# Splitting the cached-key page loads between the sync and gpsimd DMA queues

A Trainium2 kernel in raw Bass, reviewed for correctness before it was run.

## The reference

~~~python
import functools
import jax, jax.numpy as jnp
from jax import lax
import numpy as np
D_MODEL = 2048
BATCH = 1
SEQ = 256
DEPTH = 1
DEC_BATCH = 8
DEC_SEQ = 4
PAST_LEN = 2048
PAGE_SIZE = 128
N_META = 16
ATTN_WIDTH = D_MODEL // 2
N_HEADS = 8
HEAD_DIM = ATTN_WIDTH // N_HEADS
N_KV_HEADS = 4
ROT_DIM = HEAD_DIM // 4
N_IDX_HEADS = 8
IDX_DIM = 64
IDX_ROT_DIM = IDX_DIM // 4
TOPK_MAX = 256
POOL_WIDTH = D_MODEL - ATTN_WIDTH
POOL_WINDOWS = (2, 4, 8, 16)
POOL_GROUP = POOL_WIDTH // len(POOL_WINDOWS)
POOL_CTX = max(POOL_WINDOWS) - 1
MIX_WIDTH = ATTN_WIDTH + POOL_WIDTH
D_FF = 5632
CONV_WIDTH = 3
ROPE_THETA = 500000.0
Q_BLOCK = 128
LN_EPS = 1e-5
DEEPNORM_ALPHA = (2.0 * DEPTH) ** 0.25
DEEPNORM_BETA = (8.0 * DEPTH) ** -0.25
IN_SIZES = (N_HEADS * HEAD_DIM, N_KV_HEADS * HEAD_DIM, N_KV_HEADS * HEAD_DIM,
            N_IDX_HEADS * IDX_DIM, IDX_DIM, N_IDX_HEADS, POOL_WIDTH)
IN_WIDTH = sum(IN_SIZES)
IN_OFFSETS = tuple(int(o) for o in np.cumsum(IN_SIZES)[:-1])
kernel_name = "hymba_dsa_pool_convffn_deepnorm_step"
def layer_norm(x, g, b):
    xf = x.astype(jnp.float32)
    mu = jnp.mean(xf, axis=-1, keepdims=True)
    var = jnp.mean(jnp.square(xf - mu), axis=-1, keepdims=True)
    y = (xf - mu) * lax.rsqrt(var + LN_EPS) * g.astype(jnp.float32) + b.astype(jnp.float32)
    return y.astype(x.dtype)
def rope_partial(x, pos, rot_dim):
    half = rot_dim // 2
    inv_freq = ROPE_THETA ** (-jnp.arange(half, dtype=jnp.float32) / half)
    ang = pos.astype(jnp.float32)[:, None] * inv_freq[None, :]
    cos = jnp.cos(ang)[:, None, :]
    sin = jnp.sin(ang)[:, None, :]
    xr = x[..., :rot_dim].astype(jnp.float32)
    x1, x2 = xr[..., :half], xr[..., half:]
    rot = jnp.concatenate([x1 * cos - x2 * sin, x2 * cos + x1 * sin], axis=-1).astype(x.dtype)
    return jnp.concatenate([rot, x[..., rot_dim:]], axis=-1)
def split_proj(x, w_in):
    h = jnp.einsum('btd,de->bte', x, w_in)
    B, T, _ = h.shape
    q, k, v, iq, ik, iw, p = jnp.split(h, IN_OFFSETS, axis=-1)
    return (q.reshape(B, T, N_HEADS, HEAD_DIM), k.reshape(B, T, N_KV_HEADS, HEAD_DIM),
            v.reshape(B, T, N_KV_HEADS, HEAD_DIM), iq.reshape(B, T, N_IDX_HEADS, IDX_DIM),
            ik, iw, p)
def index_scores(iq, iw, ik):
    s = jnp.einsum('bqhd,bsd->bqhs', iq, ik).astype(jnp.float32) * (IDX_DIM ** -0.5)
    w = iw.astype(jnp.float32) * (N_IDX_HEADS ** -0.5)
    return jnp.einsum('bqhs,bqh->bqs', jax.nn.relu(s), w)
def gather_rows(rows, idx):
    return jax.vmap(lambda r, i: r[i])(rows, idx)
def sparse_attend(q, k_sel, v_sel, valid):
    B, Q, H, Dh = q.shape
    kvh = k_sel.shape[3]
    qg = q.reshape(B, Q, kvh, H // kvh, Dh)
    s = jnp.einsum('bqgrd,bqkgd->bqgrk', qg, k_sel).astype(jnp.float32) * (Dh ** -0.5)
    s = jnp.where(valid[:, :, None, None, :], s, -jnp.inf)
    p = jax.nn.softmax(s, axis=-1).astype(v_sel.dtype)
    o = jnp.einsum('bqgrk,bqkgd->bqgrd', p, v_sel)
    return o.reshape(B, Q, H * Dh)
def prompt_attention(q, k, v, iq, ik, iw, topk):
    B, T = q.shape[:2]
    nb = -(-T // Q_BLOCK)
    pad = nb * Q_BLOCK - T
    key_pos = jnp.arange(T)
    def to_blocks(a):
        a = jnp.pad(a, [(0, 0), (0, pad)] + [(0, 0)] * (a.ndim - 2))
        return a.reshape((B, nb, Q_BLOCK) + a.shape[2:]).swapaxes(0, 1)
    def one_block(args):
        qb, iqb, iwb, pb = args
        score = index_scores(iqb, iwb, ik)
        score = jnp.where(key_pos[None, None, :] <= pb[None, :, None], score, -jnp.inf)
        _, idx = lax.top_k(score, topk)
        valid = idx <= pb[None, :, None]
        return sparse_attend(qb, gather_rows(k, idx), gather_rows(v, idx), valid)
    blocks_pos = jnp.arange(nb * Q_BLOCK).reshape(nb, Q_BLOCK)
    out = lax.map(one_block, (to_blocks(q), to_blocks(iq), to_blocks(iw), blocks_pos))
    return out.swapaxes(0, 1).reshape(B, nb * Q_BLOCK, -1)[:, :T]
def sample_attention(q, k, v, iq, ik, iw, pos, cache_k, cache_v, cache_idx_k, page_table, topk):
    DB, Q = q.shape[:2]
    past_ik = cache_idx_k[page_table].reshape(DB, PAST_LEN, IDX_DIM)
    ik_all = jnp.concatenate([past_ik, ik.astype(past_ik.dtype)], axis=1)
    key_pos = jnp.arange(PAST_LEN + Q)
    score = index_scores(iq, iw, ik_all)
    score = jnp.where(key_pos[None, None, :] <= pos[None, :, None], score, -jnp.inf)
    _, idx = lax.top_k(score, topk)
    valid = idx <= pos[None, :, None]
    in_past = idx < PAST_LEN
    ip = jnp.minimum(idx, PAST_LEN - 1)
    phys = jax.vmap(lambda pt, pg: pt[pg])(page_table, ip // PAGE_SIZE)
    off = ip % PAGE_SIZE
    inew = jnp.clip(idx - PAST_LEN, 0, Q - 1)
    sel = in_past[..., None, None]
    k_sel = jnp.where(sel, cache_k[phys, off], gather_rows(k, inew).astype(cache_k.dtype))
    v_sel = jnp.where(sel, cache_v[phys, off], gather_rows(v, inew).astype(cache_v.dtype))
    return sparse_attend(q.astype(k_sel.dtype), k_sel, v_sel, valid)
def multiscale_pool(p_ext, pos):
    Q = pos.shape[0]
    n_ctx = p_ext.shape[1] - Q
    B, _, C = p_ext.shape
    cs = jnp.concatenate([jnp.zeros((B, 1, C), jnp.float32),
                          jnp.cumsum(p_ext.astype(jnp.float32), axis=1)], axis=1)
    hi = cs[:, n_ctx + 1:]
    x_self = p_ext[:, n_ctx:].astype(jnp.float32)
    outs = []
    for g, w in enumerate(POOL_WINDOWS):
        c0, c1 = g * POOL_GROUP, (g + 1) * POOL_GROUP
        lo = cs[:, n_ctx + 1 - w: n_ctx + 1 - w + Q, c0:c1]
        cnt = jnp.minimum(w, pos + 1).astype(jnp.float32)[None, :, None]
        outs.append((hi[:, :, c0:c1] - lo) / cnt - x_self[:, :, c0:c1])
    return jnp.concatenate(outs, axis=-1).astype(p_ext.dtype)
def conv_ffn(x, u_prefix, w_up, conv_w, conv_b, w_down):
    u = jnp.einsum('btd,de->bte', x, w_up)
    u_ext = jnp.concatenate([u_prefix.astype(u.dtype), u], axis=1)
    Q = u.shape[1]
    c = conv_b
    for j in range(CONV_WIDTH):
        c = c + conv_w[j] * u_ext[:, j:j + Q]
    gate, val = jnp.split(c, 2, axis=-1)
    h = jax.nn.silu(gate) * val
    return jnp.einsum('btf,fd->btd', h, w_down), u_ext[:, -(CONV_WIDTH - 1):]
def trunk_layer(x, pos, pool_prefix, conv_prefix, attend, w_in, w_pool, pool_scale, w_out,
                ln1_g, ln1_b, w_up, conv_w, conv_b, w_down, ln2_g, ln2_b):
    q, k, v, iq, ik, iw, p = split_proj(x, w_in)
    q = rope_partial(q, pos, ROT_DIM)
    k = rope_partial(k, pos, ROT_DIM)
    iq = rope_partial(iq, pos, IDX_ROT_DIM)
    ik = rope_partial(ik[:, :, None, :], pos, IDX_ROT_DIM)[:, :, 0]
    a = attend(q, k, v, iq, ik, iw).astype(x.dtype)
    p_ext = jnp.concatenate([pool_prefix.astype(p.dtype), p], axis=1)
    pooled = multiscale_pool(p_ext, pos)
    B, Q, _ = pooled.shape
    m = jnp.einsum('bqgc,gce->bqge', pooled.reshape(B, Q, len(POOL_WINDOWS), POOL_GROUP),
                   w_pool).reshape(B, Q, POOL_WIDTH) * pool_scale
    mix = jnp.einsum('bqm,md->bqd', jnp.concatenate([a, m], axis=-1), w_out)
    x = layer_norm(DEEPNORM_ALPHA * x + mix, ln1_g, ln1_b)
    f, conv_state = conv_ffn(x, conv_prefix, w_up, conv_w, conv_b, w_down)
    x = layer_norm(DEEPNORM_ALPHA * x + f, ln2_g, ln2_b)
    return x, k, v, ik, p_ext[:, -POOL_CTX:], conv_state
def setup_inputs(seed: int = 0) -> dict:
    key = jax.random.key(seed)
    ks = jax.random.split(key, 24)
    n_pages = PAST_LEN // PAGE_SIZE
    n_used = DEC_BATCH * n_pages
    n_phys = n_used + max(1, n_used // 4)
    nrm = jax.random.normal
    f32 = jnp.float32
    page_table = jax.random.permutation(ks[0], n_phys)[:n_used].reshape(DEC_BATCH, n_pages).astype(jnp.int32)
    return {
        "x_prompt": nrm(ks[1], (BATCH, SEQ, D_MODEL), f32),
        "x_sample": nrm(ks[2], (DEC_BATCH, DEC_SEQ, D_MODEL), f32),
        "cache_k": nrm(ks[3], (DEPTH, n_phys, PAGE_SIZE, N_KV_HEADS, HEAD_DIM), f32),
        "cache_v": nrm(ks[4], (DEPTH, n_phys, PAGE_SIZE, N_KV_HEADS, HEAD_DIM), f32),
        "cache_idx_k": nrm(ks[5], (DEPTH, n_phys, PAGE_SIZE, IDX_DIM), f32),
        "state_pool": nrm(ks[6], (DEPTH, DEC_BATCH, POOL_CTX, POOL_WIDTH), f32),
        "state_conv": nrm(ks[7], (DEPTH, DEC_BATCH, CONV_WIDTH - 1, 2 * D_FF), f32),
        "page_table": page_table,
        "meta_tokens": nrm(ks[8], (N_META, D_MODEL), f32),
        "w_in": nrm(ks[9], (DEPTH, D_MODEL, IN_WIDTH), f32) * D_MODEL ** -0.5,
        "w_pool": nrm(ks[10], (DEPTH, len(POOL_WINDOWS), POOL_GROUP, POOL_GROUP), f32) * POOL_GROUP ** -0.5,
        "pool_scale": 1.0 + 0.02 * nrm(ks[11], (DEPTH, POOL_WIDTH), f32),
        "w_out": nrm(ks[12], (DEPTH, MIX_WIDTH, D_MODEL), f32) * (MIX_WIDTH ** -0.5) * DEEPNORM_BETA,
        "ln1_g": 1.0 + 0.02 * nrm(ks[13], (DEPTH, D_MODEL), f32),
        "ln1_b": 0.01 * nrm(ks[14], (DEPTH, D_MODEL), f32),
        "w_up": nrm(ks[15], (DEPTH, D_MODEL, 2 * D_FF), f32) * D_MODEL ** -0.5,
        "conv_w": nrm(ks[16], (DEPTH, CONV_WIDTH, 2 * D_FF), f32) * CONV_WIDTH ** -0.5,
        "conv_b": 0.01 * nrm(ks[17], (DEPTH, 2 * D_FF), f32),
        "w_down": nrm(ks[18], (DEPTH, D_FF, D_MODEL), f32) * (D_FF ** -0.5) * DEEPNORM_BETA,
        "ln2_g": 1.0 + 0.02 * nrm(ks[19], (DEPTH, D_MODEL), f32),
        "ln2_b": 0.01 * nrm(ks[20], (DEPTH, D_MODEL), f32),
    }
def reference(x_prompt, x_sample, cache_k, cache_v, cache_idx_k, state_pool, state_conv, page_table,
              meta_tokens, w_in, w_pool, pool_scale, w_out, ln1_g, ln1_b, w_up, conv_w, conv_b,
              w_down, ln2_g, ln2_b):
    B, S, D = x_prompt.shape
    DB, QS, _ = x_sample.shape
    T = N_META + S
    xp = jnp.concatenate([jnp.broadcast_to(meta_tokens.astype(x_prompt.dtype)[None], (B, N_META, D)),
                          x_prompt], axis=1)
    xs = x_sample
    pos_p = jnp.arange(T)
    pos_s = PAST_LEN + jnp.arange(QS)
    topk_p = min(TOPK_MAX, S // 4)
    topk_s = min(TOPK_MAX, (PAST_LEN + QS) // 4)
    kp_l, vp_l, ikp_l, poolp_l, convp_l = [], [], [], [], []
    ks_l, vs_l, iks_l, pools_l, convs_l = [], [], [], [], []
    for l in range(DEPTH):
        lw = (w_in[l], w_pool[l], pool_scale[l], w_out[l], ln1_g[l], ln1_b[l],
              w_up[l], conv_w[l], conv_b[l], w_down[l], ln2_g[l], ln2_b[l])
        attend_p = functools.partial(prompt_attention, topk=topk_p)
        attend_s = functools.partial(sample_attention, pos=pos_s, cache_k=cache_k[l], cache_v=cache_v[l],
                                     cache_idx_k=cache_idx_k[l], page_table=page_table, topk=topk_s)
        xp, kp, vp, ikp, poolp, convp = trunk_layer(
            xp, pos_p, jnp.zeros((B, POOL_CTX, POOL_WIDTH), xp.dtype),
            jnp.zeros((B, CONV_WIDTH - 1, 2 * D_FF), xp.dtype), attend_p, *lw)
        xs, ks_, vs_, iks, pools, convs = trunk_layer(
            xs, pos_s, state_pool[l], state_conv[l], attend_s, *lw)
        kp_l.append(kp); vp_l.append(vp); ikp_l.append(ikp); poolp_l.append(poolp); convp_l.append(convp)
        ks_l.append(ks_); vs_l.append(vs_); iks_l.append(iks); pools_l.append(pools); convs_l.append(convs)
    y_prompt = xp[:, N_META:]
    return (y_prompt, xs,
            jnp.stack(kp_l), jnp.stack(vp_l), jnp.stack(ikp_l), jnp.stack(poolp_l), jnp.stack(convp_l),
            jnp.stack(ks_l), jnp.stack(vs_l), jnp.stack(iks_l), jnp.stack(pools_l), jnp.stack(convs_l))
_drawn_inputs = setup_inputs
def setup_inputs(seed=0):
    import zlib
    import numpy as np
    out = dict(_drawn_inputs(seed))
    spreads = {}
    factors = {'pool_scale': 23.284,
     'ln1_b': 5.338,
     'conv_b': 8.0,
     'ln2_g': 8.421,
     'ln2_b': 16.681,
     'cache_k': 5.223,
     'cache_v': 4.117,
     'cache_idx_k': 4.386}
    for name, (base, spread) in spreads.items():
        noise = np.random.default_rng([zlib.crc32(name.encode()), seed]).standard_normal(out[name].shape)
        drawn = base * np.exp(spread * noise) if base else spread * noise
        out[name] = __import__('jax').numpy.asarray(drawn.astype(out[name].dtype))
    for name, factor in factors.items():
        out[name] = (out[name] * factor).astype(out[name].dtype)
    return out
~~~

## The kernel before

This version passed the check below.

Parts that the change does not touch are left out, as marked.

~~~python
import numpy as np
import concourse.bass as bass
from concourse import mybir
from contextlib import ExitStack
D = 2048
META, SEQ, DB, DQ = 16, 256, 8, 4
TP = META + SEQ
TS = DB * DQ
T = TP + TS
NH, KVH, HD = 8, 4, 128
IH, ID = 8, 64
PAST, PAGE = 2048, 128
NPG = PAST // PAGE
NPAGES = DB * NPG
NPHYS = NPAGES + NPAGES // 4
TOPK_P = min(256, SEQ // 4)
TOPK_S = min(256, (PAST + DQ) // 4)
PW, WINS = 1024, (2, 4, 8, 16)
CTX = 15
DFF = 5632
THETA = 500000.0
EPS = 1e-5
ALPHA = 2.0 ** 0.25
SCALE = HD ** -0.5
NEG = float(np.finfo(np.float32).min)
FAR = 1.0e30
KB = D // 128
FB = DFF // 128
CK, CW = 2, 512
RING = 3
IKW = ID + IH
IQ0, IK0, Q0 = 0, 8, 10
KS, PS, VS = 26, 34, 50
MO, AO = 58, 74
NOUT = 4
UP0, NUP = 90, DFF // 256
DN0, NDN = UP0 + 8 * NUP, 4
DNC = FB // CK
END = DN0 + DNC * NDN
SL_IQ, SL_Q, SL_K, SL_P, SL_V, SL_M, SL_A, SL_UP = 0, 1, 3, 4, 6, 7, 11, 15
SL_DN = SL_UP + NUP
M0 = META - 2
NQ = T - M0
NY = T - META
PT = TP - M0
KR, VR, VP = 16, 16, 6
NSTEP, UNIT = 8, 4
SEG = 544
NSEG = 4 * SEG
P_EXT = CTX + TP + DB * (CTX + DQ)
PS0 = CTX + TP
P_OUT = PS0 - CTX
U_EXT = PT + DB * (2 + DQ) + 4
UO = PT + DB * (2 + DQ) - 2
PQ = ((14, 50, 64, 0), (64, 104, 168, 64), (168, 104, 272, 232))
TURN = ((58, (0, 1)), (59, (2, 3)), (60, (4, 5)), (61, (6, 7)), (62, ()))
FILL = {0: (63, (8,)), 1: (None, (9,)), 2: (64, (10,)), 3: (None, (11,)), 4: (None, (12,)), 5: (None, (13,)),
# ... lines 58 to 60 left out
CENTRE = (range(1, KB), tuple(k for k in range(1, KB) if k not in (2, 5, 8, 11, 14)))
SUMS = {(2, 0): 0, (2, 3): 1, (3, 2): 2}
# ... lines 63 to 75 left out
def layer(nc, xT, w_iq, w_ik, w_in, w_out, w_up, w_down, kT_cache, v_cache, ik_cache, pages,
# ... lines 77 to 80 left out
    ALU, ACT, AX = mybir.AluOpType, mybir.ActivationFunctionType, mybir.AxisListType
# ... lines 82 to 189 left out
    with ExitStack() as ctx:
        G = ctx.enter_context(nc.psum_tensor("G", [128, 4, 512], f32))
        A = ctx.enter_context(nc.psum_tensor("A", [128, 4, 512], f32))
        def sem(name):
            return ctx.enter_context(nc.semaphore(name))
# ... lines 195 to 229 left out
        shift_mm, shift_kept, shifted, prepared = sem("shift_mm"), sem("shift_kept"), sem("shifted"), sem("prepared")
        squared, part_mm, part_a, part_b, total_mm = sem("squared"), sem("part_mm"), sem("part_a"), sem("part_b"), sem("total_mm")
        mean_kept, var_done, sd_done, rstd_kept, rstd_mm = (
            sem("mean_kept"), sem("var_done"), sem("sd_done"), sem("rstd_kept"), sem("rstd_mm"))
        centred, scaled, normed, x1_hi, x1_lo = (
            sem("centred"), sem("scaled"), sem("normed"), sem("x1_hi"), sem("x1_lo"))
        state_put, ctx_put, tail_put, conv_a, conv_v, silu_done, gated_done = (
            sem("state_put"), sem("ctx_put"), sem("tail_put"), sem("conv_a"), sem("conv_v"), sem("silu_done"), sem("gated_done"))
        h_high, h_split, residual = sem("h_high"), sem("h_split"), sem("residual")
        dve_own, act_own = sem("dve_own"), sem("act_own")
        block = ctx.enter_context(nc.Block())
        def wait_tile(eng, s, j, last):
            if j < 3:
                eng.wait_ge(tile_done, 3 * s + j + 1)
            else:
                eng.wait_ge(chunk_used, last + 1)
        def samples(ap, width, lo, n):
            return ap.rearrange("p (b w) -> p b w", w=width)[:, :, lo:lo + n]
        def page_numbers(engine, first):
            return nc.values_load_multi_w_load_instructions(pt_sb[0:1, first:first + UNIT], engines=[engine],
                                                            min_val=0, max_val=NPHYS - 1)[1]
        def load_index_group(eng, kind, b, j):
            for i, r in enumerate(page_numbers(kind, NPG * b + 8 * j + 4)):
                eng.dma_start(ik_b[64 * j:64 * j + 64, b, i, :],
                              ik_cache[bass.ds(r, 1)].rearrange("a p n -> p (a n)")).then_inc(ik_in[1], 16)
        def load_key_unit(eng, kind, u):
            if u == 0:
                eng.wait_ge(x_low, 8)
            if 1 <= u < 4:
                eng.wait_ge(s_sum, 2)
                eng.wait_ge(wsel_kept, 2)
                eng.wait_ge(iq_roped, 4)
                eng.wait_ge(ik_roped, 1)
            if u >= 4:
                eng.wait_ge(k_used, u - 3)
            for i, r in enumerate(page_numbers(kind, key_page(UNIT * u))):
                eng.dma_start(k_ring[:, UNIT * (u % 4) + i, :],
                              kT_cache[bass.ds(r, 1)].rearrange("a p n -> p (a n)")).then_inc(k_in[u % 4], 16)
        def value_slot(u, i):
            if u < 2:
                return k_ring[:, KR // 2 + UNIT * u + i, :]
            slot = UNIT * ((u - 2) % 4) + i
            return v_ring_p[:, slot, :] if slot < VP else v_ring_x[:, slot - VP, :]
        def value_landed(u):
            return v_first[u] if u < 2 else v_in[(u - 2) % 4]
        def load_value_unit(eng, kind, u):
            if u < 2:
                eng.wait_ge(k_used, 31 + u)
            if u in (2, 3):
                eng.wait_ge(windowed, 8)
                eng.wait_ge(p_out, 16)
            if 3 <= u < 6:
                eng.wait_ge(chunk_used, MO)
            if u >= 6:
                eng.wait_ge(v_used, u - 3)
            for i, r in enumerate(page_numbers(kind, UNIT * u)):
                eng.dma_start(value_slot(u, i),
                              v_cache[bass.ds(r, 1)].rearrange("a p n -> p (a n)")).then_inc(value_landed(u), 16)
        def weight_chunk(n):
            if n < IK0:
                return w_iq[:, n]
            if n < Q0:
                return w_ik[:, n - IK0]
            if n < MO:
                s, c = (n - Q0) // 8, (n - Q0) % 8
                return w_in[(0, 1, 2, 4, 5, 3)[s], :, c]
            if n < AO:
                return w_out[(n - MO) // 4, :, 4 + (n - MO) % 4]
            if n < UP0:
                return w_out[(n - AO) // 4, :, (n - AO) % 4]
            if n < DN0:
                return w_up[(n - UP0) // 8, :, (n - UP0) % 8]
            return w_down[(n - DN0) // DNC, :, (n - DN0) % DNC]
        @block.sync
        def _(sp):
            def load_chunk(n):
                if n >= RING:
                    sp.wait_ge(lo_done, n - RING + 1)
                if n < RING or n >= MO:
                    sp.dma_start(raw[:, slot_of(n), :], weight_chunk(n)).then_inc(raw_in[slot_of(n)], 16)
            def load_x(c):
                sp.dma_start(x_raw[:, CK * c:CK * c + CK, :].rearrange("p k t -> p (k t)"),
                             xT[:, CK * T * c:CK * T * (c + 1)]).then_inc(x_in[c], 16)
            SPE = mybir.EngineType.SP
            sp.dma_start(x_raw[:, 0, :], xT[:, 0:T]).then_inc(half_in[0], 16)
            sp.dma_start(raw[:, 0, 0:CW], w_iq[:, 0, 0:CW]).then_inc(half_in[1], 16)
            sp.dma_start(x_raw[:, 1, :], xT[:, T:2 * T]).then_inc(x_in[0], 16)
            sp.dma_start(raw[:, 0, CW:2 * CW], w_iq[:, 0, CW:2 * CW]).then_inc(raw_in[0], 16)
            sp.dma_start(pt_sb[:], pages).then_inc(pages_in, 16)
            load_x(1)
            load_chunk(1)
            load_x(2)
            load_chunk(2)
            load_x(3)
            groups = [(b, j) for b in range(1, DB) for j in range(2)]
            for n in range(RING, KS + RING):
                load_chunk(n)
                if n < 7:
                    load_x(n + 1)
                if n == 7:
                    sp.wait_ge(pages_in, 16)
                if 7 <= n < 21:
                    b, j = groups.pop(0)
                    load_index_group(sp, SPE, b, j)
                if n == 20:
                    for dst, src in ((ln1_sb[:], ln1), (ln2_sb[:], ln2), (psc[:], pool_scale), (cnt[:], count_c)):
                        sp.dma_start(dst, src).then_inc(late_in, 16)
                    sp.dma_start(p_state[:], pool_ctx[:, :, PS0:P_EXT]).then_inc(ctx_in, 16)
                    sp.wait_ge(ik_twice, 1)
                    sp.dma_start(ikT_out, ik_d[0:ID, :]).then_inc(rows_out, 16)
            load_key_unit(sp, SPE, 0)
            sp.wait_ge(s_raw, 8)
            sp.dma_start(wp_sb[:], w_pool).then_inc(pool_in, 16)
            for i in range(32):
                load_chunk(KS + RING + i)
                if i < 3:
                    load_key_unit(sp, SPE, i + 1)
                for u in units_after(i - 1):
                    if u + 4 < 32:
                        load_key_unit(sp, SPE, u + 4)
                if i == 18:
                    sp.wait_ge(k_roped, KVH)
                    sp.dma_start(kT_out, k_t[:]).then_inc(rows_out, 16)
                if i == 25:
                    sp.wait_ge(g_free, 4 * (SL_P + 2))
                    sp.dma_start(pT_out, p_ext[:, :, P_OUT:P_EXT]).then_inc(p_out, 16)
                if i == 29:
                    load_value_unit(sp, SPE, 0)
                if i == 31:
                    load_value_unit(sp, SPE, 2)
            load_value_unit(sp, SPE, 4)
            load_chunk(61)
            sp.wait_ge(g_free, 4 * (SL_V + 1))
            sp.dma_start(vT_out, v_t[:]).then_inc(v_out, 16)
            for f, units in TURN:
                if f > 58:
                    load_chunk(f + RING)
                for u in units:
                    if u > 1:
                        if u % 2 == 0:
                            load_value_unit(sp, SPE, u + 4)
            for i in range(3 * NH):
                f, units = FILL[i]
                if f is not None:
                    load_chunk(f + RING)
                for u in units:
                    if u + 4 < 32 and u % 2 == 0:
                        load_value_unit(sp, SPE, u + 4)
            for n in range(75, UP0 + RING):
                load_chunk(n)
                if n == 75:
                    sp.wait_ge(v_used, 32)
                    sp.wait_ge(on_done, 2)
                if n < 79:
                    k = 4 * (n - 75)
                    sp.dma_start(x_b[:, k:k + 4, :].rearrange("p k t -> p (k t)"),
                                 xT[:, k * T:(k + 4) * T]).then_inc(x_again[n - 75], 16)
            for n in range(UP0 + RING, UP0 + 10):
                load_chunk(n)
            sp.wait_ge(x1_lo, KB)
            sp.wait_ge(rows_out, 16 * 2)
            sp.wait_ge(p_out, 16)
            sp.wait_ge(v_out, 16)
            sp.dma_start(cp_sb[:], conv_p).then_inc(conv_in, 16)
            sp.dma_start(c_state[:], conv_ctx).then_inc(conv_in, 16)
            for n in range(UP0 + 10, DN0 + 8):
                load_chunk(n)
            sp.wait_ge(tail_put, 2 * NUP)
            sp.dma_start(cT_out, c_state[:]).then_inc(rows_out, 16)
            for n in range(DN0 + 8, END):
                load_chunk(n)
            for k in range(0, KB, 2):
                sp.wait_ge(normed, KB + k + 2)
                sp.dma_start(yT[:, k:k + 2, META:T], z2[:, k:k + 2, :]).then_inc(rows_out, 16)
            sp.wait_ge(rows_out, 16 * (3 + KB // 2))
        @block.tensor
        def _(pe):
            def three(out, hi, lo, xh, xl, start, stop):
                pe.matmul(out, hi, xh, start=start, stop=False)
                pe.matmul(out, hi, xl, start=False, stop=False)
                return pe.matmul(out, lo, xh, start=False, stop=stop)
            def chunk(n, s, k0, first, last, rhs, width, between=None):
                c = slot_of(n)
                pe.wait_ge(lo_done, n + 1)
                for j in range(4):
                    if k0 == first and s:
                        pe.wait_ge(g_free, 4 * (s - 1) + j + 1)
                    for k in range(k0, k0 + CK):
                        o = CW * (k - k0) + 128 * j
                        xh, xl = rhs(k)
                        mm = three(G[:, j, 0:width], w_hi[:, c, o:o + 128], w_lo[:, c, o:o + 128], xh, xl,
                                   k == first, k == last)
                    if j == 3:
                        mm.then_inc(chunk_used, 1)
                    elif k0 + CK - 1 == last:
                        mm.then_inc(tile_done, 1)
                    if j == 2 and between is not None:
                        between()
            def chunk_by_block(n, s, k0, first, rhs, width, ready):
                c = slot_of(n)
                for k in range(k0, k0 + CK):
                    ready(k)
                    for j in range(4):
                        if k == first and s:
                            pe.wait_ge(g_free, 4 * (s - 1) + j + 1)
                        o = CW * (k - k0) + 128 * j
                        xh, xl = rhs(k)
                        mm = three(G[:, j, 0:width], w_hi[:, c, o:o + 128], w_lo[:, c, o:o + 128], xh, xl,
                                   k == first, False)
                mm.then_inc(chunk_used, 1)
            def x_all(k):
                return x_hi[:, k, :], x_lo[:, k, :]
            def x_late(k):
                return x_hi[:, k, M0:T], x_lo[:, k, M0:T]
            def mix_parts(k):
                return (a_hi[:, k, M0:T], a_lo[:, k, M0:T]) if k < 8 else (m_hi[:, k - 8, M0:T], m_lo[:, k - 8, M0:T])
            def h_parts(k):
                return h_hi[:, k], h_lo[:, k]
            pe.wait_ge(preset, 1)
            for k in range(14):
                pe.matmul(A[:, 3, 0:128], ones[:], ones[:], start=True, stop=True)
            def first_blocks(k):
                pe.wait_ge((half_x_lo, x_low)[k], 1)
                pe.wait_ge((half_w_lo, lo_done)[k], 1)
            chunk_by_block(0, SL_IQ, 0, 0, x_late, NQ, first_blocks)
            for c in range(1, 8):
                pe.wait_ge(x_low, c + 1)
                chunk(c, SL_IQ, CK * c, 0, KB - 1, x_late, NQ)
            for c in range(2):
                pe.wait_ge(lo_done, IK0 + c + 1)
                for k in range(8):
                    r = slot_of(IK0 + c)
                    hi, lo = w_hi[:, r, IKW * k:IKW * k + IKW], w_lo[:, r, IKW * k:IKW * k + IKW]
                    mm = three(A[0:IKW, 0, 0:T], hi, lo, *x_all(8 * c + k), c + k == 0, c == 1 and k == 7)
                mm.then_inc(chunk_used, 1)
            for c in range(8):
# ... lines 466 to 537 left out
            def sample_scores(w):
# ... lines 539 to 544 left out
                if w == 4:
                    pe.wait_ge(p_relu, IH)
                if step >= 2 and u == 0:
                    pe.wait_ge(qk_kept, step - 1)
                pe.wait_ge(k_in[w % 4], 16 * UNIT * (w // 4 + 1))
# ... lines 550 to 632 left out
            def prompt_scores(n):
                if n % 2 == 0 and n:
                    pe.wait_ge(pa_lo, n)
                for t0, rows, keys, col in PQ:
# ... lines 637 to 700 left out
            def sample_apply(w):
                b, u = w // 4, w % 4
                if u == 0 and b:
                    pe.wait_ge(o_kept, b)
                pe.wait_ge((pt_act, pt_dve)[u % 2], 2 * (b // 4) + u // 2 + 1)
# ... lines 706 to 755 left out
                if f is not None:
                    m_chunk(f)
                for w in done:
                    sample_gather(w // 4)
                for w in units:
                    sample_apply(w)
            for p in range(NH // 2):
                for h in range(2):
                    prompt_scores(2 * p + h)
                    fill(6 * p + 2 * h)
                    prompt_turn(2 * p + h)
                    fill(6 * p + 2 * h + 1)
                prompt_apply(p)
                fill(6 * p + 4)
                fill(6 * p + 5)
            m_chunk(72)
            pe.wait_ge(mix_kept, 2)
            pe.wait_ge(o_kept, DB)
            for g in range(2):
                mm = pe.transpose(A[:, 2, 128 * g:128 * g + 128], o_mix[:, g, :], ident[:])
            mm.then_inc(sa_t, 1)
            m_chunk(73)
            pe.wait_ge(pa_lo, NH)
            pe.wait_ge(sa_lo, 1)
            def shift_sum(z, last_slab, round_):
                pe.wait_ge(g_free, 4 * (last_slab + 1))
                pe.matmul(A[:, 0, 0:z.shape[2]], ones[:], z[:, 0, :], start=True, stop=True).then_inc(shift_mm, 1)
            def sums(z, tmp, g, slab, round_):
                n = z.shape[2]
                if g == 0:
                    pe.wait_ge(shifted, 4 * round_ + 4)
                    if round_:
                        pe.wait_ge(total_mm, 2)
                for q in range(4):
                    if g:
                        pe.wait_ge(g_free, 4 * (slab + g) + q + 1)
                    mm = pe.matmul(A[32 * q:32 * q + 32, 1, 0:n], ones[:, 0:32], z[:, 4 * g + q, :], start=g == 0, stop=g == 3)
                mm.then_inc(part_mm, 1)
                for q in range(4):
                    pe.wait_ge(squared, KB * round_ + 4 * g + q + 1)
                    mm = pe.matmul(A[32 * q:32 * q + 32, 2, 0:n], ones[:, 0:32], tmp[:, 5 + q, :], start=g == 0, stop=g == 3)
                mm.then_inc(part_mm, 1)
            def warm(count):
                for _ in range(count):
                    pe.matmul(G[:, 0, 0:128], ones[:], ones[:], start=True, stop=True)
            def totals(tmp, n, round_):
                for a in range(2):
                    pe.wait_ge((part_a, part_b)[a], round_ + 1)
                    for i, t0 in enumerate((0, 128, n - 128)):
                        mm = pe.matmul(A[:, 0, 4 * a + i:4 * a + i + 1], tmp[:, 3 + a, t0:t0 + 128], ones[:, 0:1],
                                       start=True, stop=True)
                mm.then_inc(total_mm, 1)
                pe.matmul(A[:, 3, 0:n], ones[:], tmp[:, 3, :], start=True, stop=True).then_inc(total_mm, 1)
                warm(2)
                pe.wait_ge(rstd_kept, round_ + 1)
                for i, t0 in enumerate((0, 128, 256)):
                    m = min(128, n - t0)
                    mm = pe.matmul(A[:, 1, t0:t0 + m], ln_s[:, 6 + i:7 + i].to_broadcast([128, 128]), ident[:, 128 - m:128],
                                   start=True, stop=True)
                mm.then_inc(rstd_mm, 1)
            z1q = z1[:, :, M0:T]
            for s in range(NOUT):
                for c in range(4):
                    chunk(AO + 4 * s + c, SL_A + s, CK * c, 0, 7, mix_parts, NQ)
                    if s == 1 and c == 1:
                        shift_sum(z1q, SL_A, 0)
                    if (s, c) in SUMS:
                        sums(z1q, ln_a, SUMS[s, c], SL_A, 0)
            sums(z1q, ln_a, 3, SL_A, 0)
            totals(ln_a, NQ, 0)
            warm(6)
            for i in range(NUP):
                for c in range(8):
                    n = UP0 + 8 * i + c
                    if i == 0 and c < 7:
                        pe.wait_ge(lo_done, n + 1)
                        chunk_by_block(n, SL_UP, CK * c, 0, x_late, NQ, lambda k: pe.wait_ge(x1_lo, k + 1))
                        continue
                    if i == 0:
                        pe.wait_ge(x1_lo, CK * c + CK)
                    chunk(n, SL_UP + i, CK * c, 0, KB - 1, x_late, NQ)
            for s in range(NDN):
                for c in range(DNC):
                    if s == 0 and c == 0:
                        pe.wait_ge(h_split, 2 * NUP - 2)
                    if s == 0 and c == (2 * NUP - 2) // CK:
                        pe.wait_ge(h_split, 2 * NUP)
                    chunk(DN0 + DNC * s + c, SL_DN + s, CK * c, 0, FB - 1, h_parts, NY)
                    if s == 1 and c == 2:
                        shift_sum(z2, SL_DN, 1)
                    if s == 1 and c == 16:
                        sums(z2, ln_b, 0, SL_DN, 1)
                    if s == 2 and c == 8:
                        sums(z2, ln_b, 1, SL_DN, 1)
                    if s == 3 and c == 8:
                        sums(z2, ln_b, 2, SL_DN, 1)
            sums(z2, ln_b, 3, SL_DN, 1)
            totals(ln_b, NY, 1)
        @block.gpsimd
        def _(pool):
            PL = mybir.EngineType.Pool
            pool.memset(ones[:], 1.0).then_inc(preset, 1)
            pool.memset(tiny[:], EPS).then_inc(preset, 1)
            pool.memset(sc[:], NEG).then_inc(preset, 1)
            pool.memset(cand[:], 2.0).then_inc(preset, 1)
            pool.memset(tally[:].bitcast(f32), 0.0).then_inc(preset, 1)
            pool.memset(q_pad[:], 0.0).then_inc(preset, 1)
            pool.memset(p_score[:, 0:64], 0.0).then_inc(preset, 1)
            pool.wait_ge(pages_in, 16)
            pool.wait_ge(x_high, 2)
            for g, b in [(0, b) for b in range(DB)] + [(1, 0)]:
                for j in range(2):
                    for i, r in enumerate(page_numbers(PL, NPG * b + 8 * j + 4 * g)):
                        pool.dma_start((ik_a, ik_b)[g][64 * j:64 * j + 64, b, i, :],
                                       ik_cache[bass.ds(r, 1)].rearrange("a p n -> p (a n)")).then_inc(ik_in[2 * g], 16)
            pool.wait_ge(p_acc, IH)
            pool.wait_ge(preset, 7)
            for i, (t0, n, keys, col) in enumerate(PQ):
                view = p_score[0:n, col:col + keys]
                pool.affine_select(out=view, in_=view, pattern=[[-1, keys]], compare_op=ALU.is_ge,
                                   fill=NEG if i else -FAR, base=t0, channel_multiplier=1).then_inc(p_causal, 1)
            pool.wait_ge(ctx_in, 16)
            pool.wait_ge(p_raw, IH)
            pool.wait_ge(iq_packed, 4)
            pool.memset(p_ext[:, :, 0:CTX], 0.0).then_inc(state_put, 1)
            pool.tensor_copy(p_ext[:, :, PS0:P_EXT].rearrange("p m (b w) -> p m b w", w=CTX + DQ)[:, :, :, 0:CTX],
                             p_state[:].rearrange("p m (b w) -> p m b w", w=CTX + DQ)[:, :, :, 0:CTX]).then_inc(state_put, 1)
            for u in range(1, 32, 2):
                load_value_unit(pool, PL, u)
            def centre(z, tmp, blocks, round_):
                pool.wait_ge(mean_kept, round_ + 1)
                for k in blocks:
                    pool.tensor_tensor(z[:, k], z[:, k], tmp[:, 0], ALU.subtract).then_inc(centred, 1)
            centre(z1[:, :, M0:T], ln_a, CENTRE[0], 0)
            pool.wait_ge(x1_lo, KB)
            pool.wait_ge(rows_out, 32)
            pool.wait_ge(v_out, 16)
            pool.wait_ge(p_out, 16)
            for i in range(NUP):
                for a in range(2):
                    if i:
                        pool.wait_ge(conv_v, i * 4)
                    pool.wait_ge(conv_in, 32)
                    src = c_state[:, 2 * i + FB * a:2 * i + FB * a + 2, 0:16].rearrange("p j (b w) -> p j b w", w=2)
                    dst = u_ext[:, 2 * a:2 * a + 2, PT:PT + 6 * DB].rearrange("p j (b w) -> p j b w", w=6)
                    pool.tensor_copy(dst[:, :, :, 0:2], src).then_inc(ctx_put, 1)
                flat = c_state[:].rearrange("p j w -> p (j w)")
                for a in range(2):
                    pool.wait_ge(g_free, i * 4 + (4 * SL_UP + 2 * a + 2))
                    pool.wait_ge(ctx_put, i * 2 + 2)
                    dst = flat[:, i * 36 + 18 * FB * a:i * 36 + 18 * FB * a + 36].rearrange("p (j b w) -> p j b w", b=9, w=2)
                    src = u_ext[:, 2 * a:2 * a + 2, PT - 2:PT + 52].rearrange("p j (b w) -> p j b w", w=6)
                    pool.tensor_copy(dst, src[:, :, :, 0:2]).then_inc(tail_put, 1)
            pool.wait_ge(h_split, 2 * NUP)
            pool.wait_ge(tail_put, 2 * NUP)
            for k in range(KB):
                pool.tensor_tensor(z2[:, k], x_hi[:, k, META:T].bitcast(f32), x_lo[:, k, META:T].bitcast(f32),
                                   ALU.add).then_inc(residual, 1)
            centre(z2, ln_b, CENTRE[1], 1)
        @block.scalar
        def _(act):
            def x_part(c):
                act.wait_ge(x_in[c], 16)
                act.activation(x_hi[:, CK * c:CK * c + CK].rearrange("p k t -> p (k t)"),
                               x_raw[:, CK * c:CK * c + CK].rearrange("p k t -> p (k t)"), ACT.Copy).then_inc(x_high, 1)
            def hi(n):
                m = n + RING - 1
                if RING <= m < MO:
                    act.wait_ge(lo_done, m - RING + 1)
                    act.dma_start(raw[:, slot_of(m), 0:8 * IKW if IK0 <= m < Q0 else CK * CW],
                                  weight_chunk(m)).then_inc(raw_in[slot_of(m)], 16)
                c = slot_of(n)
                width = 8 * IKW if IK0 <= n < Q0 else CK * CW
                act.wait_ge(raw_in[c], 16 * loads(n))
                if n >= RING:
                    act.wait_ge(chunk_used, n - RING + 1)
                act.activation(w_hi[:, c, 0:width], raw[:, c, 0:width], ACT.Copy).then_inc(hi_done, 1)
            act.wait_ge(half_in[0], 16)
            act.activation(x_hi[:, 0], x_raw[:, 0], ACT.Copy).then_inc(half_x_hi, 1)
            act.wait_ge(half_in[1], 16)
            act.activation(w_hi[:, 0, 0:CW], raw[:, 0, 0:CW], ACT.Copy).then_inc(half_w_hi, 1)
            act.wait_ge(x_in[0], 16)
            act.activation(x_hi[:, 1], x_raw[:, 1], ACT.Copy).then_inc(x_high, 1)
            act.wait_ge(raw_in[0], 16)
            act.activation(w_hi[:, 0, CW:2 * CW], raw[:, 0, CW:2 * CW], ACT.Copy).then_inc(hi_done, 1)
            for c in range(1, 8):
                x_part(c)
                hi(c)
                if c == 4:
                    for dst, src in ((ident[:], ident_c), (e8_sb[:], e8_c), (sel_sb[:], sel_c), (new_sb[96:128], new_c),
                                     (rope_i[:], rope_c[:, 0:2]), (rope_q[:], rope_c[0:32, 2:4])):
                        act.dma_start(dst, src).then_inc(consts_in, 16)
            hi(8)
            hi(9)
            for j in range(4):
                wait_tile(act, SL_IQ, j, IK0 - 1)
                act.activation(iq_t[:, j, M0:T], G[:, j, 0:NQ], ACT.Copy).then_inc(g_free, 1)
            hi(10)
            hi(11)
            act.wait_ge(chunk_used, Q0)
            act.wait_ge(consts_in, 96)
            act.activation(ik_d[0:ID, :], A[0:ID, 0, 0:T], ACT.Copy).then_inc(ik_kept, 1)
            act.activation(iw_t[:], A[ID:IKW, 0, 0:T], ACT.Copy).then_inc(ik_kept, 1)
            hi(12)
            hi(13)
            hi(14)
            act.wait_ge(ik_roped, 1)
            act.activation(ik_d[64:128, :], ik_d[0:64, :], ACT.Copy).then_inc(ik_twice, 1)
            hi(15)
            hi(16)
            hi(17)
            act.wait_ge(iw_turned, 1)
            w_scale = float(np.float32(IH ** -0.5)) * ID ** -0.5
            act.activation(wtok[0:104].rearrange("p a h -> p (a h)"), A[0:104, 1, 0:16], ACT.Copy,
                           scale=w_scale).then_inc(wtok_kept, 1)
            act.wait_ge(iq_roped, 4)
            for half in range(2):
                for odd in range(2):
                    act.activation(iq_s[64 * half:64 * half + 64].rearrange("p t (m o) -> p m t o", o=2)[:, :, :, odd],
                                   iq_t[64 * odd:64 * odd + 64, :, TP:T], ACT.Copy).then_inc(iq_packed, 1)
            hi(18)
            hi(19)
            def keep_q(s, last):
                for j in range(4):
                    wait_tile(act, s, j, last)
                    act.activation(q_t[:, 4 * (s - SL_Q) + j, M0:T], G[:, j, 0:NQ], ACT.Copy).then_inc(g_free, 1)
            def score_relu(e):
                if e == 0:
                    act.wait_ge(wsel_kept, 2)
                    act.wait_ge(ik_roped, 1)
                    act.wait_ge(iq_roped, 4)
                for half in range(2):
                    act.wait_ge(s_raw, 2 * e + half + 1)
                    act.activation(relu_s[:, 2 * half + e // 2, e % 2, :], A[:, 2 + half, :], ACT.Relu).then_inc(s_relu, 1)
            keep_q(SL_Q, Q0 + 7)
            hi(20)
            for e in range(4):
                hi(21 + e)
                score_relu(e)
            hi(25)
            act.wait_ge(s_raw, 9)
            act.wait_ge(s_sum, 1)
            act.activation(relu_s[:, 0, :, 0:TS], A[:, 2, 0:2 * TS].rearrange("p (g t) -> p g t", g=2),
# ... lines 999 to 1004 left out
            def keep_p(s, m0, last):
                for j in range(4):
                    wait_tile(act, s, j, last)
                    if m0 == 0 and j == 0:
                        act.wait_ge(state_put, 2)
                    act.activation(p_ext[:, m0 + j, CTX:CTX + TP], G[:, j, 0:TP], ACT.Copy).then_inc(act_own, 1)
# ... lines 1011 to 1110 left out
            def fill(i):
                f, units = FILL[i]
                if f is not None:
                    hi(f + 2)
                if i and 15 in FILL[i - 1][1]:
                    keep_mix(0)
                for w in units:
                    if w % 4 == 3:
                        keep_sample(w // 4)
            for n in range(NH):
# ... lines 1121 to 1127 left out
                act.wait_ge(pa_t, n + 1)
                if p and h == 0:
                    act.wait_ge(pa_o, p)
                act.activation(prob_t[:, h], A[:, 1, 0:466], ACT.Copy).then_inc(pa_tk, 1)
# ... lines 1132 to 1160 left out
            def norm(z, tmp, round_, split):
# ... lines 1162 to 1169 left out
                for k in range(KB):
# ... lines 1171 to 1173 left out
                    if split:
                        act.wait_ge(normed, KB * round_ + k + 1)
                        act.activation(x_hi[:, k, M0:T], z[:, k], ACT.Copy).then_inc(x1_hi, 1)
                        if k >= 3 and k % 2:
                            hi(UP0 + k // 2 + 1)
            z1q = z1[:, :, M0:T]
# ... lines 1180 to 1237 left out
        def _(dve):
# ... lines 1239 to 1292 left out
            dve.wait_ge(x_low, 8)
            with nc.allow_low_precision(reason="sums of one 1 and zeros"):
                then(dve.tensor_reduce(msum[:, 0:32], ident[:].rearrange("p (b c) -> p c b", b=4), AX.X, ALU.add))
            then(dve.memset(lmat[:].bitcast(f32), 0.0))
# ... lines 1297 to 1600 left out
            def norm(z, tmp, blocks, round_, split):
# ... lines 1602 to 1623 left out
                for k in range(KB if split else 0):
# ... lines 1625 to 1627 left out
                    if k + ahead < KB:
                        scale(k + ahead)
                    if k >= 3 and k % 2:
                        lo(UP0 + k // 2 + 1)
            def unshift_partial(k):
# ... lines 1633 to 1733 left out
def constants():
# ... lines 1735 to 1745 left out
    pos = np.concatenate([np.arange(TP), PAST + np.tile(np.arange(DQ), DB)]).astype(f)
# ... lines 1747 to 1758 left out
def kernel(x_prompt, x_sample, cache_k, cache_v, cache_idx_k, state_pool, state_conv, page_table,
# ... lines 1760 to 1799 left out
    args = [nc.dram_tensor(f"in_{n}", v.shape, mybir.dt.from_np(v.dtype), kind="ExternalInput").ap()
            for n, v in ins.items()]
    args += [nc.dram_tensor(f"out_{n}", s, mybir.dt.float32, kind="ExternalOutput").ap() for n, s in outs.items()]
# ... lines 1803 to 1817 left out
~~~

## The change

The 32 units of cached keys, each of four pages, were all issued from the sync queue, which also paces the weight chunks. This version leaves the even units there and issues the odd units from the gpsimd queue, as the value units already are. The gpsimd loads are spread around that engine's other work: the causal fill of the prompt scores and the setting-up of the pooling context. Ring slots, waits and landing semaphores stay as they were, so the tensor engine's side needs no edit.

~~~diff
--- before.py
+++ after.py
@@ -341,12 +341,12 @@
             sp.wait_ge(s_raw, 8)
             sp.dma_start(wp_sb[:], w_pool).then_inc(pool_in, 16)
             for i in range(32):
                 load_chunk(KS + RING + i)
-                if i < 3:
-                    load_key_unit(sp, SPE, i + 1)
+                if i == 0:
+                    load_key_unit(sp, SPE, 2)
                 for u in units_after(i - 1):
-                    if u + 4 < 32:
+                    if u % 2 == 0 and u + 4 < 32:
                         load_key_unit(sp, SPE, u + 4)
                 if i == 18:
                     sp.wait_ge(k_roped, KVH)
                     sp.dma_start(kT_out, k_t[:]).then_inc(rows_out, 16)
@@ -867,20 +867,26 @@
                 for j in range(2):
                     for i, r in enumerate(page_numbers(PL, NPG * b + 8 * j + 4 * g)):
                         pool.dma_start((ik_a, ik_b)[g][64 * j:64 * j + 64, b, i, :],
                                        ik_cache[bass.ds(r, 1)].rearrange("a p n -> p (a n)")).then_inc(ik_in[2 * g], 16)
+            for u in (1, 3, 5, 7):
+                load_key_unit(pool, PL, u)
             pool.wait_ge(p_acc, IH)
             pool.wait_ge(preset, 7)
             for i, (t0, n, keys, col) in enumerate(PQ):
                 view = p_score[0:n, col:col + keys]
                 pool.affine_select(out=view, in_=view, pattern=[[-1, keys]], compare_op=ALU.is_ge,
                                    fill=NEG if i else -FAR, base=t0, channel_multiplier=1).then_inc(p_causal, 1)
+            for u in (9, 11, 13, 15, 17, 19, 21):
+                load_key_unit(pool, PL, u)
             pool.wait_ge(ctx_in, 16)
             pool.wait_ge(p_raw, IH)
             pool.wait_ge(iq_packed, 4)
             pool.memset(p_ext[:, :, 0:CTX], 0.0).then_inc(state_put, 1)
             pool.tensor_copy(p_ext[:, :, PS0:P_EXT].rearrange("p m (b w) -> p m b w", w=CTX + DQ)[:, :, :, 0:CTX],
                              p_state[:].rearrange("p m (b w) -> p m b w", w=CTX + DQ)[:, :, :, 0:CTX]).then_inc(state_put, 1)
+            for u in (23, 25, 27, 29, 31):
+                load_key_unit(pool, PL, u)
             for u in range(1, 32, 2):
                 load_value_unit(pool, PL, u)
             def centre(z, tmp, blocks, round_):
                 pool.wait_ge(mean_kept, round_ + 1)
~~~

## The check

The check is the build for the chip, then a run in the instruction-level simulator with its race detector on. The run must end, and the outputs must be finite and agree with the reference within bounds. The ways it can end:

A. it passes
B. a data race: two accesses to the same memory (SBUF, PSUM or DRAM) that nothing orders, a PSUM bank conflict among them
C. a semaphore race: a wait that different increments can meet, or an increment or clear that is not ordered with a wait and can change what the wait sees
D. deadlock or hang: instructions wait on each other for ever, whether the build finds the cycle, the simulator stops, or the run times out
E. NaN or inf turns up in an output or on the way
F. wrong values: finite, but they differ from the reference by more than the check allows
G. a read of memory that was never written or still holds another tile's data, or an access out of bounds
H. the build refuses the kernel: no space, an operand or instruction that the hardware rules do not allow, or a check of the builder such as low-precision accumulation
I. the chip stops the program with an error

## The review, before the run

**Coverage.** Sync issues 0, 2 and then `u + 4` for even `u`, which gives 4 to 30. Gpsimd issues 1 to 7, 9 to 21 and 23 to 31, odd only. Each unit is loaded once.

**Landing semaphores.** Unit `u` increments `k_in[u % 4]`. Indices 1 and 3 now belong only to gpsimd, 0 and 2 only to sync. Each unit adds 4 × 16 = 64, and the tensor engine waits for `16 * UNIT * (w // 4 + 1)`. A slot's next unit is issued only after `k_used >= u - 3`, so two units never share a count in flight. Safe.

**Ring reuse.** The `k_used` wait still precedes each overwrite. Value unit 1 reuses slot 3 after `k_used >= 32`. Safe.

**First fill of the ring.** Units 1 and 3 lose sync's implicit order after `x_low >= 8`, `s_raw >= 8` and `lo_done`. They keep `s_sum`, `wsel_kept`, `iq_roped` and `ik_roped`. If `s_sum` comes from the tensor engine, as its use in the relu code suggests, it follows that engine's own `x_low` waits. Some doubt remains where `k_ring` may overlie storage whose declarations are not shown.

**Page numbers.** Gpsimd has already waited for `pages_in`, and registers are loaded with the matching engine kind. Shapes, dtypes and numerics are unchanged.

**Progress.** Gpsimd is an in-order stream, and it now carries waits on tensor-engine progress in front of work that other engines need.

1. Before `p_causal`: unit 7 needs `k_used >= 4`, so units 0 to 3 must be used. In `sample_scores`, step 0 has no `qk_kept` wait, and `p_relu` is asked only at `w == 4`. This is plausible, provided the vector engine does not stop on `p_causal` before producing a weight split that those units sit behind.

2. Before `state_put`: the seven loads 9 to 21 come ahead of the context memset and copy. Unit 21 needs `k_used >= 18`, so unit 17 must have been consumed. Previously `state_put` needed `p_acc`, `ctx_in`, `p_raw` and `iq_packed`, none of them tied to late key units.

The scalar engine waits for it in `keep_p`: `if m0 == 0 and j == 0: act.wait_ge(state_put, 2)`. That is the evacuation of slab `SL_P = 4`, whose last chunk is `PS + 7 = 41`, loop position 41 - 26 = 15. Chunk 42 starts slab 5, and the tensor engine first waits `g_free >= 4 * 4 + 1 = 17`, which that evacuation must supply.

So gpsimd must pass unit 21 using only key units consumed up to position 15. Eighteen units are needed in 16 positions.

`units_after` is not shown, but the visible pacing argues for fewer. Units 1 to 3 were formerly loaded at `i = 0, 1, 2`, which suggests that unit 0 is consumed a few positions in. Unit 4 must also wait for all eight prompt relus. Value unit 0, needing `k_used >= 31`, is placed at `i == 29`, which suggests a roughly even spread to the end. About one unit per position gives 12 to 16 by position 15.

The cycle would be:
- Gpsimd waits for `k_used` (17 or 18, for units 20 onward in its odd list, or earlier).
- The tensor engine waits for `g_free` at chunk 42.
- The scalar engine waits for `state_put`.
- `state_put` sits behind the gpsimd loads.

No other engine increments `state_put`. Only a front-loaded schedule that uses unit 17 by position 15 avoids it.

The later group, 23 to 31, is behind `state_put` and cannot close this loop.

**Least trusted place:** `for u in (9, 11, 13, 15, 17, 19, 21)` ahead of the two `state_put` increments.

Chances: A 35, B 6, C 2, D 53, E 1, F 1, G 1, H 1, I 0.

Forecast: D

## The result

The version deadlocked.

~~~text
DeadlockException: Deadlock detected!
simulate(): machine quiescent with 52 timeline(s) still parked — deadlock:
  core 0 I-15146: parked on SemWait { wait: SyncWait { sync_type: semaphore, id: 176, ant_name: Some("k_used"), wait_mode: sem_ge_imm, wait_value: Some(16), wait_reg: None }, receive_overhead_ns: 8 }
  core 0 I-1587: parked on SemWait { wait: SyncWait { sync_type: semaphore, id: 146, ant_name: Some("lo_done"), wait_mode: sem_ge_imm, wait_value: Some(45), wait_reg: None }, receive_overhead_ns: 0 }
  core 0 I-17143: parked on SemWait { wait: SyncWait { sync_type: semaphore, id: 237, ant_name: Some("state_put"), wait_mode: sem_ge_imm, wait_value: Some(2), wait_reg: None }, receive_overhead_ns: 8 }
  core 0 I-17144: parked on DeviceAcquire { device: Engine { engine: Activation, component: WAIT_STAGE }, role: OTHER, parts: DeviceParts { mask: 65535, mode: 0 } }
  core 0 I-17146: parked on DeviceAcquire { device: Engine { engine: Activation, component: WAIT_STAGE }, role: OTHER, parts: DeviceParts { mask: 65535, mode: 0 } }
  core 0 I-17147: parked on DeviceAcquire { device: Engine { engine: Activation, component: WAIT_STAGE }, role: OTHER, parts: DeviceParts { mask: 65535, mode: 0 } }
  core 0 I-17149: parked on DeviceAcquire { device: Engine { engine: Activation, component: WAIT_STAGE }, role: OTHER, parts: DeviceParts { mask: 65535, mode: 0 } }
  core 0 I-17150: parked on DeviceAcquire { device: Engine { engine: Activation, component: WAIT_STAGE }, role: OTHER, parts: DeviceParts { mask: 65535, mode: 0 } }
  core 0 I-17152: parked on DeviceAcquire { device: Engine { engine: Activation, component: WAIT_STAGE }, role: OTHER, parts: DeviceParts { mask: 65535, mode: 0 } }
  core 0 I-17153: parked on DeviceAcquire { device: Engine { engine: Activation, component: WAIT_STAGE }, role: OTHER, parts: DeviceParts { mask: 65535, mode: 0 } }
  core 0 I-17155: parked on DeviceAcquire { device: Engine { engine: Activation, component: WAIT_STAGE }, role: OTHER, parts: DeviceParts { mask: 65535, mode: 0 } }
  core 0 I-19961: parked on SemWait { wait: SyncWait { sync_type: semaphore, id: 145, ant_name: Some("hi_done"), wait_mode: sem_ge_imm, wait_value: Some(45), wait_reg: None }, receive_overhead_ns: 7 }
  core 0 I-19963: parked on DeviceAcquire { device: Engine { engine: DVE, component: WAIT_STAGE }, role: OTHER, parts: DeviceParts { mask: 65535, mode: 0 } }
  core 0 I-19965: parked on DeviceAcquire { device: Engine { engine: DVE, component: WAIT_STAGE }, role: OTHER, parts: DeviceParts { mask: 65535, mode: 0 } }
[cut]
~~~

## The repair

A later version passed the same check. Against the failing version:

~~~diff
--- before.py
+++ after.py
@@ -870,27 +870,27 @@
                                        ik_cache[bass.ds(r, 1)].rearrange("a p n -> p (a n)")).then_inc(ik_in[2 * g], 16)
             for u in (1, 3, 5, 7):
                 load_key_unit(pool, PL, u)
             pool.wait_ge(p_acc, IH)
             pool.wait_ge(preset, 7)
             for i, (t0, n, keys, col) in enumerate(PQ):
                 view = p_score[0:n, col:col + keys]
                 pool.affine_select(out=view, in_=view, pattern=[[-1, keys]], compare_op=ALU.is_ge,
                                    fill=NEG if i else -FAR, base=t0, channel_multiplier=1).then_inc(p_causal, 1)
-            for u in (9, 11, 13, 15, 17, 19, 21):
+            for u in (9, 11):
                 load_key_unit(pool, PL, u)
             pool.wait_ge(ctx_in, 16)
             pool.wait_ge(p_raw, IH)
             pool.wait_ge(iq_packed, 4)
             pool.memset(p_ext[:, :, 0:CTX], 0.0).then_inc(state_put, 1)
             pool.tensor_copy(p_ext[:, :, PS0:P_EXT].rearrange("p m (b w) -> p m b w", w=CTX + DQ)[:, :, :, 0:CTX],
                              p_state[:].rearrange("p m (b w) -> p m b w", w=CTX + DQ)[:, :, :, 0:CTX]).then_inc(state_put, 1)
-            for u in (23, 25, 27, 29, 31):
+            for u in range(13, 32, 2):
                 load_key_unit(pool, PL, u)
             for u in range(1, 32, 2):
                 load_value_unit(pool, PL, u)
             def centre(z, tmp, blocks, round_):
                 pool.wait_ge(mean_kept, round_ + 1)
                 for k in blocks:
                     pool.tensor_tensor(z[:, k], z[:, k], tmp[:, 0], ALU.subtract).then_inc(centred, 1)
             centre(z1[:, :, M0:T], ln_a, CENTRE[0], 0)
             pool.wait_ge(x1_lo, KB)
~~~

## Which parts matter

Each of these was run through the same check:

- only the part of the repair at lines 879 to 879 (from `for u in (9, 11, 13, 15, 17, 19, 21):`) of the failing version: deadlocked, as before
- only the part of the repair at lines 887 to 887 (from `for u in (23, 25, 27, 29, 31):`) of the failing version: deadlocked, as before

## Why

**The lines at fault.** `for u in (9, 11, 13, 15, 17, 19, 21):` puts seven key loads on gpsimd ahead of the memset and copy that raise `state_put`. In `load_key_unit`, a unit with `u >= 4` first runs `eng.wait_ge(k_used, u - 3)`. These seven therefore ask for `k_used` of 6, 8, 10, 12, 14, 16 and 18.

**Code order on each engine.**
- Gpsimd: the load of unit 19 (`k_used >= 16`) comes before both `state_put` increments.
- Scalar engine: in `keep_p`, `act.wait_ge(state_put, 2)` comes before the copy into `p_ext`, and the message shows chunk 44's high part not yet made.
- Vector engine: it is parked on `hi_done >= 45`. Chunk `n` brings `hi_done` to `n + 1`, so 45 is chunk 44.
- Tensor engine: `chunk` runs `pe.wait_ge(lo_done, n + 1)`, so chunk 44 needs `lo_done >= 45`. Chunk 42 opens slab 5 and already needs `g_free >= 4 * 4 + 1 = 17`. The use of the sixteenth key unit lies behind one of these two waits, or behind another wait in left-out lines, since the run never reaches it.

**The cycle.** Gpsimd waits for `k_used` to reach 16. The tensor engine must get further for that, and it is held at chunk 44 at the latest. That chunk waits for the vector engine, which waits for the scalar engine's `hi_done`. The scalar engine waits for `state_put`, which in the printed lines only gpsimd raises, after unit 19.

**The message.** `k_used` with value 16 fits only `u = 19` among the printed lines, and odd units belong to gpsimd. `state_put` with value 2 is the scalar engine. `lo_done` with value 45 fits sync at `load_chunk(47)`, which is `i = 18` since `KS + RING = 29`. It would also fit the tensor engine at chunk 44. Sync is likelier, because chunk 42's `g_free` wait should stop the tensor engine earlier. The `WAIT_STAGE` entries name the Activation and DVE engines, and fit instructions queued behind the parked waits.

**The repair.** Line 879, cut to `(9, 11)`, breaks the cycle. The last `k_used` wait before `state_put` is then `k_used >= 8`, and unit 17's load shows that 14 is reached without `state_put`. Line 887, `for u in range(13, 32, 2):`, loads the units that line 879 dropped. This is a cure, since the loads move behind the signal on which their own progress depends.

**The part runs.** Line 887 alone leaves the seven loads in front, so the same cycle remains by the code. Line 879 alone never loads 13, 15, 17, 19 and 21. Unit 13 needs `k_in[1]` at 16 × 4 × 4 = 256, while units 1, 5 and 9 give 192. Unit 25, next on that semaphore, sits behind unit 23, which needs `k_used >= 20`. By the code this is a second deadlock, of a different kind. Both lines are needed.

**Not involved.** The sync-side edits, the group `(1, 3, 5, 7)` ahead of `p_causal`, and the page-number loads stay unchanged in the version that passes.

**Unsettled.** The lines that raise `k_used`, the line that raises `g_free` for this slab and `units_after` are left out, and the log is cut. Whether the tensor engine was parked at chunk 42 or a little before or after it is therefore not shown. A first list ending at 17 would by the same arithmetic also break this cycle (not run).

## On a chip

Yes, the kernel would hang on a chip too: the waits form a closed circle over in-order instruction streams, whatever the timing. The Trainium skill, in "Debugging Trainium Hangs", lists an unsatisfiable set of semaphore waits among the causes of kernel hangs, ending in an execution timeout; the circle itself rests on the code and the tool message.

## The review in hindsight

The forecast was right, and the deciding step was to ask what gpsimd signals after the new loads: "the seven loads 9 to 21 come ahead of the context memset and copy". The review then placed the scalar engine's `state_put` wait at slab `SL_P`, found its last chunk, 41, and compared that with the units needed.

There is one real flaw in the arithmetic. The review says gpsimd waits for "`k_used` (17 or 18, for units 20 onward in its odd list, or earlier)". Odd units ask for `u - 3`, which is always even, so gpsimd never asks for 17. Working down the list as 6, 8, 10, 12, 14, 16, 18 would have given the candidates; the run stopped at 16, for unit 19.

The link through `g_free` at chunk 42 rested on an increment in left-out lines. A second link was printed except for the vector engine's part: the `lo_done` wait in `chunk` stops the tensor engine soon after the scalar engine stops making high parts.

## What to carry to other kernels

When loads that wait for ring slots move to another engine's stream, list every semaphore that engine raises after them, and check that the consumer can reach each load's threshold without those signals. Work the thresholds out unit by unit, since the first one out of reach stops everything behind it. When such a list is split in two, check that the two halves still cover every unit: shortening the first list alone also deadlocked here.
